# A change to a kernel

A Trainium2 kernel in raw Bass. Each change is traced through the code before it is run; then its result is given, and at the end why.

## The inputs

From the reference program:

~~~python
D_MODEL = 1024
BATCH = 1
SEQ = 256
DEPTH = 1
M_HEADS = 4
M_HEAD_DIM = 128
M_WIDTH = M_HEADS * M_HEAD_DIM
M_CHUNK = 128
CONV_WIDTH = 4
N_HEADS = 8
N_KV_GROUPS = 2
N_REP = N_HEADS // N_KV_GROUPS
N_HEAD_DIM = 64
N_WIDTH = N_HEADS * N_HEAD_DIM
N_KV_WIDTH = N_KV_GROUPS * N_HEAD_DIM
CMP_BLOCK = 32
CMP_STRIDE = 16
CMP_HIDDEN = 2 * N_HEAD_DIM
SEL_BLOCK = 64
SEL_TOPK = 16
WINDOW = 512
NSA_Q_BLOCK = 64
REL_BUCKETS = 32
REL_MAX_DIST = 1024
N_BRANCH = 2
BRANCH_WIDTH = 512
D_FF = -(-8 * D_MODEL // (3 * 256)) * 256
RMS_EPS = 1e-6
BIG = 1e9
IN_SIZES = (M_WIDTH, M_WIDTH, M_WIDTH, M_WIDTH, M_HEADS, M_HEADS,
            N_WIDTH, 6 * N_KV_WIDTH, 3 * N_HEADS, N_BRANCH * D_MODEL)
D_IN_TOTAL = sum(IN_SIZES)
MEM_LEN = 256
EPS = 1e-6
GLA_HEADS = 4
GLA_DK = D_MODEL // 8
GLA_DV = D_MODEL // 4
GLA_GATE_RANK = 16
GLA_GATE_TEMP = 16.0
GLA_CHUNK = 64
DSA_HEADS = 8
DSA_KV_HEADS = 2
DSA_HEAD_DIM = 128
IDX_HEADS = 8
IDX_DIM = 64
IDX_TOPK_MAX = 256
Q_BLOCK = 128
def setup_inputs(seed=0):
    out = dict(first_inputs(seed))
    for name, value in second_inputs(seed + 1).items():
        if name != "x":
            out[name + "_2"] = value
    return out
def setup_inputs(seed=0):
    import zlib
    import numpy as np
    out = dict(_drawn_inputs(seed))
    spreads = {}
    factors = {'g_mlstm_head': 5.229,
     'g_mem_2': 8.0,
     'b_gla_a2_2': 3.368,
     'gla_norm_2': 45.553,
     'dsa_q_norm_2': 38.992,
     'dsa_k_norm_2': 35.07,
     'idx_k_norm_2': 19.335,
     'mem_q_norm_2': 8.0,
     'mem_k_norm_2': 8.0,
     'b_r1_2': 64.0,
     'b_r2_2': 48.096,
     'g_ffn_2': 8.0}
    for name, (base, spread) in spreads.items():
        noise = np.random.default_rng([zlib.crc32(name.encode()), seed]).standard_normal(out[name].shape)
        drawn = base * np.exp(spread * noise) if base else spread * noise
        out[name] = jnp.asarray(drawn.astype(out[name].dtype))
    for name, factor in factors.items():
        out[name] = (out[name] * factor).astype(out[name].dtype)
    return out
~~~

## The kernel

This version passes the check below. Parts that the changes do not touch are left out, as marked.

~~~python
from contextlib import ExitStack
import math
import numpy as np
import concourse.bass as bass
from concourse import mybir
F32 = mybir.dt.float32
F32R = mybir.dt.float32r
ALU = mybir.AluOpType
ACT = mybir.ActivationFunctionType
AX = mybir.AxisListType
P = 128
T = 256
TT = T // P
# ... lines 14 to 16 left out
NEG = -1e30
SW = 256
RING = 3
MH, MD = 4, 128
NH, NG, ND = 8, 2, 64
NREP = NH // NG
CMP_BLOCK, CMP_STRIDE = 32, 16
NCMP = (T - CMP_BLOCK) // CMP_STRIDE + 1
CMP_PAIRS = CMP_BLOCK // 2
BUCKETS, MAX_DIST = 32, 1024
FF = -(-8 * D // (3 * 256)) * 256
M_W, N_W, N_KV = MH * MD, NH * ND, NG * ND
# ... lines 29 to 35 left out
GH, GK, GV, GRANK, GCHUNK = 4, 128, 256, 16, 64
GTEMP = 16.0
DH, DG, DD = 8, 2, 128
# ... lines 39 to 55 left out
MARK = -3e38
def bucket(dist):
    n = np.maximum(dist, 0)
    half = BUCKETS // 2
    nf = np.maximum(n, 1).astype(np.float32)
    large = half + (np.log(nf / np.float32(half)) / np.float32(math.log(MAX_DIST / half))
                    * np.float32(BUCKETS - half)).astype(np.int32)
    return np.where(n < half, n, np.minimum(large, BUCKETS - 1))
def one_hot(dist):
# ... lines 65 to 71 stand in the diff
    le = (i[:, None] <= i[None, :]).astype(f)
    same = (i[:, None] // GCHUNK == i[None, :] // GCHUNK).astype(f)
    after = (i[None, :] > i[:, None]).astype(f)
    t = np.arange(T)
    ends = np.arange(NCMP) * CMP_STRIDE + CMP_BLOCK - 1
    seen = (ends[None, :] <= t[:, None]).astype(f)
    return {
        "c_ident": np.eye(P, dtype=f),
        "c_tri": le,
        "c_tri64": le * same,
        "c_mask_after": after * f(NEG),
        "c_mask_before": after.T * f(-NEG),
# ... lines 84 to 90 stand in the diff
class Count:
    def __init__(self, sem, plan):
        self.sem, self.plan, self.n = sem, plan, 0
    def did(self, *step):
        self.n += 1
        self.plan[step] = self.n
        return self.sem, 1
    def done(self, *step):
        return self.sem, self.plan.get(step, 1)
def program(nc, dram, out, plan):
    ctx = ExitStack()
    first_ctx, second_ctx = ExitStack(), ExitStack()
    def sb(name, shape, dtype=F32, into=None):
# ... lines 104 to 108 left out
    def spread(ap, *dims):
        return bass.AP(tensor=ap.tensor, offset=ap.offset, ap=[list(ap.ap[0])] + [list(d) for d in dims])
    def along(ap, n):
        return spread(ap, (ap.ap[-1][0], ap.shape[-1]), (0, n))
# ... lines 113 to 121 left out
    cols = sb("cols", [P, 2, P])
# ... lines 123 to 131 left out
    bank = [ctx.enter_context(nc.psum_tensor(f"bank{b}", [P, 512], F32)) for b in range(8)]
# ... lines 133 to 138 left out
    ROW = {}
    for tile, vectors in enumerate(VECTORS):
        at = 0
        for name, n in vectors:
            ROW[name] = (tile, at)
            at += n
    NROWS = [sum(n for _, n in v) for v in VECTORS]
    def col(name, i=0):
        tile, at = ROW[name]
        return cols[:, tile, at + i:at + i + 1]
# ... lines 149 to 159 stand in the diff
    w_cmp2v = one("w_cmp2v", [P, ND])
    b_vo = one("b_vo", [P, 2 * M_W])
    b_small = one("b_small", [P, 8 + 3 * NH])
    b_vs = one("b_vs", [P, 2, N_KV])
    b_fg = one("b_fg", [P, MH])
    qk_pre = one("qk_pre", [P, 8, 3 + T])
    qk = one("qk", [P, 8, T])
# ... lines 167 to 169 left out
    gate_in = one("gate_in", [P, TT, 8 + 3 * NH])
    nsa_gate = one("nsa_gate", [P, TT, 3 * NH])
# ... lines 172 to 174 left out
    v_sw = one("v_sw", [P, 2, TT, N_KV])
# ... lines 176 to 204 left out
    vc = one("vc", [NCMP, NG, ND])
    lc = one("lc", [P, TT, NH, NCMP])
# ... lines 207 to 209 left out
    pcT = qk_pre[0:NCMP, :, :].rearrange("p a b -> p (a b)")[:, 0:TT * NH * P]\
        .rearrange("p (t h q) -> p t h q", t=TT, h=NH)
    lg = xn[:, :, :].rearrange("p t (h k) -> p t h k", h=NREP)
    mx = one("mx", [P, 2, NREP])
    sm = one("sm", [P, 2, NREP])
    aT = qk[:, :, :].rearrange("p (b t h) (i q) -> p b t (h i) q", b=2, t=TT, i=2)
    first_ctx.close()
    def two(name, shape, dtype=F32):
        return sb(name, shape, dtype, into=second_ctx)
# ... lines 219 to 250 left out
    mem = gv
# ... lines 252 to 279 left out
    pick = two("pick", [P, TT, T])
    smx = two("smx", [P, 2, 4])
    ssm = two("ssm", [P, 2, 4])
    probT = two("probT", [P, TT, 4, P])
    comb_all = gla_end[:, 0:NEXP * T].rearrange("p (e t) -> p e t", e=NEXP)
    second_ctx.close()
    loads = {n: sem("load_" + n) for n in ("x", "const", "rows", "rows2", "broadcast", "rel", "small", "cmp", "rev", "copies", "strip", "twice", "mem", "second",
# ... lines 287 to 291 left out
    setup_pe, setup_vec, setup_act, setup_pool = (count("setup_" + e) for e in ("pe", "vec", "act", "pool"))
# ... lines 293 to 295 left out
    ns_pe, ns_vec, ns_act = (count("nsa_" + e) for e in ("pe", "vec", "act"))
# ... lines 297 to 308 left out
    b2_pe, b2_vec, b2_act, b2_pool = (count("second_" + e) for e in ("pe", "vec", "act", "pool"))
# ... lines 310 to 321 left out
    SLAB, at = {}, 0
# ... lines 323 to 372 left out
    def split_slabs(pe, name, tokens, hi, lo, start, end):
        for j in range(start, end):
# ... lines 375 to 377 left out
            for n in range(2):
                for k in range(KT):
                    if name == "memkv" and j == 0 and n == 0:
                        x_parts_wait(pe, "mem", k)
# ... lines 382 to 394 left out
    def norm_scale(vec, name, src, dst=None):
# ... lines 396 to 405 left out
    def turn(pe, name, src, n, *ready):
        for w in ready:
            pe.wait_ge(*w)
        for k in range(n):
            for t in range(TT):
                at = (k % 2) * T + t * P
                ins = pe.transpose(bank[4 + k // 2][:, at:at + P], src[:, t, k * P:(k + 1) * P], ident[:, :])
            ins.then_inc(*norm_pe.did("turn", name, k))
    def turned(act, name, n, dst, gain):
        for k in range(n):
            act.wait_ge(*norm_pe.done("turn", name, k | 1 if k | 1 < n else k))
            act.activation(dst[:, k, :], bank[4 + k // 2][:, (k % 2) * T:(k % 2 + 1) * T], ACT.Copy,
                           scale=gain(k)).then_inc(*norm_act.did("gain", name, k))
    def attend(pe, name, logits, values, meanwhile):
# ... lines 420 to 426 stand in the diff
                    for i, (a, b) in enumerate(parts):
                        ins = pe.matmul(dst, a, b, start=(i == 0), stop=(i == len(parts) - 1))
            ins.then_inc(*b2_pe.did("lg", name, tt, g))
        put_logits(0)
        for n, (tt, g) in enumerate(units):
            if n + 1 < len(units):
# ... lines 433 to 435 left out
            if n:
                pe.wait_ge(*b2_act.done("probT", name, *units[n - 1], 0 if units[n - 1][0] == 0 and name != "mem" else 1))
            tiles = 2 if name == "mem" else tt + 1
            for kt in range(tiles):
# ... lines 440 to 442 left out
                ins.then_inc(*b2_pe.did("probT", name, tt, g, kt))
            pe.wait_ge(*b2_act.done("probT", name, tt, g, tiles - 1))
            if n:
                pe.wait_ge(*b2_act.done("o", name, *units[n - 1]))
            for dst, parts in values(tt, g):
                for i, (a, b) in enumerate(parts):
                    ins = pe.matmul(dst, a, b, start=(i == 0), stop=(i == len(parts) - 1))
            ins.then_inc(*b2_pe.did("o", name, tt, g))
    def attend_vec(vec, name, masked, meanwhile):
        units = [(tt, g) for tt in range(TT) for g in range(1 if name == "mem" else DG)]
        for n, (tt, g) in enumerate(units):
            K = T if name == "mem" else (tt + 1) * P
            hs = 512 // K
            l = lg[:, n % 2, :, 0:K]
# ... lines 457 to 477 stand in the diff
            meanwhile(n)
    def attend_act(act, name, store, meanwhile):
# ... lines 480 to 487 stand in the diff
                act.activation(probT[:, kt, :, :], bank[6 + kt][:, :].rearrange("p (h q) -> p h q", h=4), ACT.Copy)\
                   .then_inc(*b2_act.did("probT", name, tt, g, kt))
            act.wait_ge(*b2_pe.done("o", name, tt, g))
            store(tt, g)
    def norm_turn(pe, name, *ready):
        turn(pe, name, xn, KT, norm_vec.done("scale", name, TT - 1), *ready)
    def norm_gain(act, name, gain, dst):
        act.wait_ge(*setup_vec.done("cols", ROW[gain][0]))
        turned(act, name, KT, dst, lambda k: col(gain, k))
    def head_norm(vec, name, src, heads, size):
        flat = src.rearrange("p t n -> p (t n)")
# ... lines 499 to 502 left out
        vec.tensor_reduce(sums, s2.rearrange("p (n d) -> p n d", d=size), AX.X, ALU.add)\
           .then_inc(*norm_vec.did("sum", name))
        vec.wait_ge(*norm_vec.done("sum", name))
# ... lines 506 to 508 left out
        vec.tensor_tensor(grouped, grouped, along(sums, size), ALU.mult).then_inc(*norm_vec.did("scaled", name))
# ... lines 510 to 513 left out
    def units_load(sp, first, n, base, gate, up, down):
        def put(q, turn_, src, i=0):
# ... lines 516 to 520 left out
            dst = ring[:, s % RING, :, :]
            if turn_:
                dst = dst.rearrange("p (n a) c -> p n (a c)", n=2)
            sp.dma_start(dst, src).then_inc(slab_loaded[s % RING], 16)
        for q, src in enumerate((gate(0), up(0), gate(1))):
# ... lines 526 to 584 left out
    def x_parts(vec, name, src, hi, lo):
        for k in range(KT):
            vec.wait_ge(*norm_act.done("gain", name, k))
            vec.tensor_copy(hi[:, k, :], src[:, k, :]).then_inc(xT_hi_ready, 1)
# ... lines 589 to 597 left out
    def unit_lo(vec, first, base, q, i=0):
# ... lines 599 to 647 left out
    def row_load(eng, name, src, lo=0, hi=P):
        tile, at = ROW[name]
        n = src.shape[0]
        eng.dma_start(rows[at:at + n, tile, lo:hi], src).then_inc(loads["rows2" if tile else "rows"], 16)
# ... lines 652 to 655 left out
    def _(sp):
        sp.dma_start(x[:, :, :], dram["x"][0].rearrange("(t p) d -> p t d", p=P)).then_inc(loads["x"], 16)
# ... lines 658 to 670 left out
        tile, at = ROW["b_kv"]
        sp.dma_start(rows[at:at + 3, tile, :], vector_rows(b_in[C_KV:C_KV + 3 * N_KV])).then_inc(loads["rows"], 16)
        sp.dma_start(rows[at + 3:at + 4, tile, :], vector_rows(b_in[C_KV + 4 * N_KV:C_KV + 5 * N_KV]))\
            .then_inc(loads["rows"], 16)
# ... lines 675 to 678 left out
        for name, matrix, c, n in STREAM:
# ... lines 680 to 695 left out
            if name == "kv":
                sp.wait_ge(loads["rev"], 16)
                sp.dma_start(dram["rev_copies"], spread(dram["rev"], (0, P), (1, REV))).then_inc(loads["copies"], 16)
                sp.wait_ge(loads["copies"], 16)
                src = bass.AP(tensor=dram["rev_copies"].tensor, offset=P - 1,
                              ap=[[REV - 1, P], [P * REV, NH], [1, T]])
                sp.dma_start(strip[:, :, :], src).then_inc(loads["strip"], 16)
        sp.wait_ge(*b2_vec.done("y", 1))
        sp.wait_ge(*b2_act.done("y", 1))
        sp.dma_start(out.rearrange("z (t p) d -> p (z t) d", p=P), x[:, :, :]).then_inc(stored, 16)
        sp.wait_ge(stored, 16)
    @block.gpsimd
    def _(pool):
        pool.memset(ones[:, :], 1.0).then_inc(*setup_pool.did("ones"))
# ... lines 710 to 715 stand in the diff
        row_load(pool, "g_dk", vector_rows(dram["dsa_k_norm_2"][0]))
        for lo in (0, IDIM):
            row_load(pool, "g_ik", dram["idx_k_norm_2"], lo, lo + IDIM)
        row_load(pool, "g_mq", vector_rows(dram["mem_q_norm_2"][0]))
        row_load(pool, "g_mk", vector_rows(dram["mem_k_norm_2"][0]))
        row_load(pool, "g_gla", vector_rows(dram["gla_norm_2"][0]))
        row_load(pool, "b_gate", vector_rows(dram["b_gate_2"][0]))
        row_load(pool, "g_ffn2", vector_rows(dram["g_ffn_2"][0]))
        pool.wait_ge(*setup_pool.done("minus_half"))
# ... lines 725 to 728 left out
        for name in ("ffn", "mem", "final", "mix2"):
# ... lines 730 to 733 left out
    ROW_LOADS = (10, 11)
    @block.scalar
    def _(act):
        def load(dst, src, name):
            act.dma_start(dst, src).then_inc(loads[name], 16)
        for dst, name in ((ident, "c_ident"), (tri, "c_tri"), (tri64, "c_tri64"), (mask_after, "c_mask_after"),
                          (mask_before, "c_mask_before"), (causal, "c_causal")):
# ... lines 741 to 747 stand in the diff
        b_in = dram["b_in"][0]
        load(small[:, :, 0:8], weights("w_in", C_MI, 8), "small")
        load(small[:, :, 8:32], weights("w_in", C_NGATE, 3 * NH), "small")
        norm_gain(act, "mix", "g_mix", xT)
        load(g_fin[:, :], dram["g_final"].partition_broadcast(P), "g_fin")
        load(b_vo[:, :], b_in[C_MV:C_MI].partition_broadcast(P), "broadcast")
        load(b_small[:, 0:8], b_in[C_MI:C_NQ].partition_broadcast(P), "broadcast")
        load(b_small[:, 8:32], b_in[C_NGATE:C_MERGE].partition_broadcast(P), "broadcast")
        load(b_vs[:, 0, :], b_in[C_KV + 3 * N_KV:C_KV + 4 * N_KV].partition_broadcast(P), "broadcast")
        load(b_vs[:, 1, :], b_in[C_KV + 5 * N_KV:C_KV + 6 * N_KV].partition_broadcast(P), "broadcast")
        load(b_fg[:, :], dram["b_fgate"][0].partition_broadcast(P), "broadcast")
        for j in range(2):
            load(w_cmp1[:, j, :, :], dram["w_cmp1"][0, j].rearrange("(n p) h -> p n h", p=P), "cmp")
# ... lines 761 to 763 left out
        act.wait_ge(*setup_vec.done("rev"))
        load(dram["rev"], rev[:, :], "rev")
        for j in range(4):
            slab_out(act, "qk", j)
            for n in range(2):
                act.activation(qk_pre[:, 2 * j + n, 3:3 + T], half(SLAB["qk"] + j, n), ACT.Identity,
                               bias=col("b_qk", 2 * j + n)).then_inc(*half_read(SLAB["qk"] + j))
# ... lines 771 to 775 left out
        for j in range(2):
            bias = col("b_kv", j)
# ... lines 778 to 781 left out
        for j in range(2):
            slab_out(act, "kv", 1 + j)
            s = SLAB["kv"] + 1 + j
            bias = col("b_kv", 2 + j)
# ... lines 786 to 790 left out
        for dst, src in ((cmp_in[ND:P, :, 0, 0:T], cmp_in[0:ND, :, 0, 1:T + 1]),
                         (cmp_in[0:ND, :, 1, 1:T + 1], cmp_in[ND:P, :, 1, 0:T]),
                         (kT[ND:P, :, 0, :], kT[0:ND, :, 0, :]), (kT[0:ND, :, 1, :], kT[ND:P, :, 1, :])):
            act.dma_start(dst, src).then_inc(loads["twice"], 16)
# ... lines 795 to 797 left out
        act.activation(nsa_gate[:, :, :], gate_in[:, :, 8:32], ACT.Sigmoid).then_inc(*ns_act.did("gate"))
        act.wait_ge(*ml_vec.done("fa"))
        act.activation(fe[:, :, :], fa[:, :, :], ACT.Exp, scale=-1.0).then_inc(*ml_act.did("fe"))
        act.wait_ge(*ml_act.done("fe"))
        act.activation(fe[:, :, :], fe[:, :, :], ACT.Ln, bias=1.0).then_inc(*ml_act.did("ln"))
        def merge_gate(j):
            slab_out(act, "merge", j)
            for n in range(2):
                act.activation(mergeT[:, 2 * j + n, :], half(SLAB["merge"] + j, n), ACT.Sigmoid,
                               bias=col("b_merge", 2 * j + n)).then_inc(*half_read(SLAB["merge"] + j))
        merge_gate(0)
        merge_gate(1)
        act.wait_ge(*ns_pe.done("hid"))
        act.activation(hid_s[:, :, :], bank[4][:, 0:2 * NG * NCMP].rearrange("p (j n) -> p j n", j=2),
                       ACT.Sigmoid).then_inc(*ns_act.did("hid_s"))
        merge_gate(2)
        merge_gate(3)
        for c in range(TT):
            act.wait_ge(*ml_vec.done("yy", c))
            act.activation(yy[:, c, :, :], yy[:, c, :, :], ACT.Exp, scale=-1.0).then_inc(*ml_act.did("yy", c))
        act.wait_ge(*ml_vec.done("w_st"))
        act.activation(w_st[:, :, :], w_st[:, :, :], ACT.Exp).then_inc(*ml_act.did("w_st"))
        act.wait_ge(*ml_vec.done("em"))
        act.activation(em[:, :, :], em[:, :, :], ACT.Exp, scale=-1.0).then_inc(*ml_act.did("em"))
# ... lines 822 to 840 left out
        act.wait_ge(*ns_vec.done("lc"))
        act.activation(ec[:, :, :, :], lc[:, :, :, :], ACT.Exp).then_inc(*ns_act.did("ec"))
        merge_gate(7)
        for n, b in enumerate((7, 4, 5, 6)):
            act.wait_ge(*ns_pe.done("pcT", n))
            act.activation(pcT[:, n // 2, (n % 2) * 4:(n % 2) * 4 + 4, :],
                           bank[b][0:NCMP, :].rearrange("p (h q) -> p h q", h=4),
                           ACT.Copy).then_inc(*ns_act.did("pcT", n))
# ... lines 849 to 856 stand in the diff
                    act.wait_ge(*ns_pe.done("av", (u - 2) // 2))
                act.activation(aT[:, br, kt, :, :], bank[6 + kt][:, :].rearrange("p (h q) -> p h q", h=NREP),
                               ACT.Copy).then_inc(*ns_act.did("aT", u, kt))
            if br == 1 and g == 1:
                act.wait_ge(*ns_pe.done("av", u // 2))
                act.activation(ysT[:, 4:8, tt * P:tt * P + P],
                               bank[2 + tt][:, :].rearrange("p (h q) -> p h q", h=4),
                               ACT.Copy).then_inc(*ns_act.did("yT", tt))
        norm_square(act, "ffn", x, *all_out(SLAB["out"] + 3))
        load(mem[:, :, :], dram["mem_2"][0].rearrange("(t p) d -> p t d", p=P), "mem")
        load(b_r[:, 0:NGRP], dram["b_r1_2"][0].partition_broadcast(P), "second")
        load(b_r[:, NGRP:], dram["b_r2_2"][0].partition_broadcast(P), "second")
        load(iota4[:, :], dram["c_iota4"], "router")
# ... lines 870 to 940 left out
        def store_mem(tt, g):
            for b in range(2):
                act.activation(o_mT[:, 4 * b:4 * b + 4, tt * P:(tt + 1) * P],
                               bank[2 + b][:, :].rearrange("p (k q) -> p k q", k=4), ACT.Copy)\
                   .then_inc(*(b2_act.did("o", "mem", tt, g) if b else b2_act.did("o_", "mem", tt, g)))
# ... lines 946 to 951 left out
        act.activation(lz[:, :, :], lz[:, :, :], ACT.Exp, scale=-1.0).then_inc(*b2_act.did("lz"))
        act.wait_ge(*b2_act.done("lz"))
        act.activation(lz[:, :, :], lz[:, :, :], ACT.Ln, bias=1.0).then_inc(*b2_act.did("ln"))
        gvg_out(7, 8)
        for t in range(TT):
            act.wait_ge(*b2_pe.done("cum", t))
# ... lines 958 to 960 left out
        act.activation(ex[:, :, :], cum[:, :, :], ACT.Exp, scale=1 / GTEMP).then_inc(*b2_act.did("ex", 0))
        act.activation(ki[:, :, :], cum[:, :, :], ACT.Exp, scale=-1 / GTEMP).then_inc(*b2_act.did("ex", 1))
# ... lines 963 to 965 left out
        act.activation(ex[:, :, :], cum[:, :, :], ACT.Exp, scale=1 / GTEMP).then_inc(*b2_act.did("ex", 2))
        for t in range(TT):
            act.wait_ge(*b2_pe.done("ke_tok", t))
# ... lines 969 to 980 left out
        for t in range(TT):
            K = (t + 1) * P
            act.wait_ge(*b2_pe.done("idx", t))
            if t:
                act.wait_ge(*b2_vec.done("idx", 0, IH - 1))
            for b in range(4):
                odd, i = b % 2, 2 * (b // 2)
                src = bank[2 + b][:, :].rearrange("p (h k) -> p h k", h=2)[:, :, 0:K]
# ... lines 989 to 1007 left out
        act.activation(r_tmp[:, :, 0:NGRP], r_tmp[:, :, 0:NGRP], ACT.Exp).then_inc(*b2_act.did("g_exp"))
        act.wait_ge(*b2_vec.done("l2"))
        act.activation(r_s[:, 5, :], r_s[:, 4, :], ACT.Exp).then_inc(*b2_act.did("e_exp"))
        def shares():
            for n in range(8):
                act.wait_ge(*b2_pe.done("comb", n))
# ... lines 1014 to 1022 left out
    def _(vec):
        tt_, ts_, stt_ = vec.tensor_tensor, vec.tensor_scalar, vec.scalar_tensor_tensor
        def columns(tile):
            vec.wait_ge(*setup_pe.done("cols", tile))
            vec.tensor_copy(cols[:, tile, 0:NROWS[tile]], bank[2 + tile][:, 0:NROWS[tile]])\
               .then_inc(*setup_vec.did("cols", tile))
        norm_scale(vec, "mix", x)
# ... lines 1030 to 1039 stand in the diff
            vec.wait_ge(*setup_pool.done("pad"))
            for n in range(8):
                w = cols[:, ROW["conv"][0], ROW["conv"][1] + 8 * j + n:ROW["conv"][1] + 8 * j + n + 1]
                if j == 0:
                    ts_(qk[:, n, :], qk_pre[:, n, 0:T], w, None, ALU.mult).then_inc(*ml_vec.did("conv0", n))
                    continue
                vec.wait_ge(*ml_vec.done(f"conv{j - 1}", n))
                stt_(qk[:, n, :], qk_pre[:, n, j:j + T], w, qk[:, n, :], ALU.mult, ALU.add)\
                    .then_inc(*ml_vec.did(f"conv{j}" if j < 3 else "conv", n))
        vec.wait_ge(loads["broadcast"], 16 * 6)
        for j in range(4):
            slab_out(vec, "vo", j)
            s = SLAB["vo"] + j
            for t in range(TT):
                if j < 2:
                    dst = v1[:, t, 2 * j:2 * j + 2, 0:MD]
                    src = half(s, t).rearrange("p (h d) -> p h d", h=2)
                    b = b_vo[:, j * SW:(j + 1) * SW].rearrange("p (h d) -> p h d", h=2)
                else:
                    dst, src = sig_o[:, t, (j - 2) * SW:(j - 1) * SW], half(s, t)
                    b = b_vo[:, j * SW:(j + 1) * SW]
                tt_(dst, src, b, ALU.add).then_inc(*half_read(s))
            conv_tap(j)
        vec.wait_ge(*in1_pe.done("small"))
        tt_(gate_in[:, :, :], bank[4][:, 0:64].rearrange("p (t n) -> p t n", t=TT),
            spread(b_small[:, :], (0, TT), (1, 32)), ALU.add).then_inc(*in1_vec.did("gate_in"))
# ... lines 1066 to 1075 left out
        for j in range(2):
            s = SLAB["kv"] + 1 + j
            other_half(vec, s)
            tt_(v_sw[:, j, :, :], half(s, 1).rearrange("p (t n) -> p t n", t=TT),
                spread(b_vs[:, j, :], (0, TT), (1, N_KV)), ALU.add).then_inc(*half_read(s))
# ... lines 1081 to 1085 left out
        vec.wait_ge(loads["twice"], 16 * 4)
        for j in range(2):
            for g in range(NG):
                blocks = spread(cmp_in[:, j, g, 1:], (2, CMP_PAIRS), (CMP_STRIDE, NCMP))
                tile, at = ROW["pe"]
# ... lines 1091 to 1093 left out
        stt_(lf[:, :, :], fz[:, :, :], 0.0, fe[:, :, :], ALU.min, ALU.subtract).then_inc(*ml_vec.did("lf"))
        vec.wait_ge(*ns_act.done("hid_s"))
        tt_(hid[:, :, :], hid_s[:, :, :], bank[4][:, 0:2 * NG * NCMP].rearrange("p (j n) -> p j n", j=2), ALU.mult)\
            .then_inc(*ns_vec.did("hid"))
        vec.wait_ge(*ns_pe.done("kcT"))
        vec.tensor_copy(kcT[:, :], bank[5][:, 0:NG * NCMP]).then_inc(*ns_vec.did("kcT"))
        vec.tensor_copy(vc[:, :, :], bank[5][0:NCMP, 128:128 + NG * ND].rearrange("p (g d) -> p g d", g=NG))\
           .then_inc(*ns_vec.did("vc"))
# ... lines 1102 to 1105 left out
        tt_(cc[:, :, :], gate_in[:, :, 0:4], bc[:, 0, :, :], ALU.subtract).then_inc(*ml_vec.did("cc"))
        for c in range(TT):
            vec.wait_ge(*ml_pe.done("crow", c))
            row = bank[5 + c][:, :].rearrange("p (h j) -> p h j", h=MH)
            if c == 0:
                vec.tensor_reduce(cx[:, :], row, AX.X, ALU.max).then_inc(*ml_vec.did("cx"))
            tt_(yy[:, c, :, :], row, spread(mask_after[:, :], (0, MH), (1, P)), ALU.add)\
                .then_inc(*ml_vec.did("masked", c))
        for c in range(TT):
            vec.wait_ge(*ml_vec.done("masked", c))
            vec.tensor_reduce(cm[:, c, :], yy[:, c, :, :], AX.X, ALU.max).then_inc(*ml_vec.did("cm", c))
        vec.wait_ge(*ml_vec.done("cm", 1))
        stt_(m1[:, :], cx[:, :], 0.0, bc[:, 1, 0, :], ALU.max, ALU.add).then_inc(*ml_vec.did("m1"))
        ts_(mm[:, 0, :], cm[:, 0, :], 0.0, None, ALU.max).then_inc(*ml_vec.did("mm", 0))
# ... lines 1120 to 1123 left out
        tt_(w_st[:, 0, :], w_st[:, 0, :], m1[:, :], ALU.subtract).then_inc(*ml_vec.did("a0m"))
        tt_(w_st[:, 1, :], m1[:, :], mm[:, 1, :], ALU.subtract).then_inc(*ml_vec.did("s_inter"))
        ts_(w_st[:, 2, :], m1[:, :], 0.0, None, ALU.mult).then_inc(*ml_vec.did("w_st"))
# ... lines 1127 to 1139 left out
        tt_(wv[:, :, :], v1[:, 0, :, :], along(w_st[:, 0, :], MD + 1), ALU.mult).then_inc(*ml_vec.did("wv"))
# ... lines 1141 to 1156 left out
        for c in range(TT):
            tt_(hn[:, c, :, :], hh[:, c, :, 0:MD], along(den[:, c, :], MD), ALU.mult).then_inc(*ml_vec.did("hn", c))
# ... lines 1159 to 1161 left out
        for c in range(TT):
            vec.wait_ge(*ml_vec.done("hsq", c))
            vec.tensor_reduce(den[:, c, :], hsq[:, c, :, :], AX.X, ALU.add).then_inc(*ml_vec.did("ssq", c))
        vec.wait_ge(*ml_vec.done("ssq", 1))
        ts_(den[:, :, :], den[:, :, :], 1.0 / MD, EPS, ALU.mult, ALU.add).then_inc(*ml_vec.did("var"))
        vec.wait_ge(*ml_pool.done("root"))
        for c in range(TT):
            tt_(hn[:, c, :, :], hn[:, c, :, :], along(den[:, c, :], MD), ALU.mult).then_inc(*ml_vec.did("hn2", c))
        vec.wait_ge(*ml_act.done("sig_o"))
        for c in range(TT):
# ... lines 1172 to 1183 stand in the diff
        vec.wait_ge(*ns_vec.done("mc"))
        flat = lc[:, :, :, :].rearrange("p t h c -> p (t h) c")
        tt_(flat, flat, along(mc[:, :, :].rearrange("p t h -> p (t h)"), NCMP), ALU.subtract)\
            .then_inc(*ns_vec.did("lc"))
        vec.wait_ge(*ns_act.done("ec"))
        for t in range(TT):
            tt_(ec[:, t, :, :], ec[:, t, :, :], spread(seen[:, t, :], (0, NH), (1, NCMP)), ALU.mult)\
                .then_inc(*ns_vec.did("ec_", t))
        vec.wait_ge(*ns_vec.done("ec_", 1))
        vec.tensor_reduce(sc[:, :, :], ec[:, :, :, :], AX.X, ALU.add).then_inc(*ns_vec.did("sc"))
        vec.wait_ge(*ns_vec.done("sc"))
        ts_(sc[:, :, :], sc[:, :, :], 1e-30, None, ALU.max).then_inc(*ns_vec.did("sc1"))
        vec.wait_ge(*ns_vec.done("sc1"))
        vec.reciprocal(sc[:, :, :], sc[:, :, :]).then_inc(*ns_vec.did("sc2"))
        vec.wait_ge(*ns_vec.done("sc2"))
        vec.wait_ge(*ns_act.done("gate"))
        gates = nsa_gate[:, :, :].rearrange("p t (h b) -> p t h b", b=3)
        tt_(sc[:, :, :], sc[:, :, :], gates[:, :, :, 0], ALU.mult).then_inc(*ns_vec.did("sc3"))
        vec.wait_ge(*ns_vec.done("sc3"))
# ... lines 1203 to 1228 stand in the diff
                gates[:, tt, g * NREP:(g + 1) * NREP, 1 + br].rearrange("p (i o) -> p o i", o=2), ALU.mult)\
                .then_inc(*ns_vec.did("gs", u))
            vec.wait_ge(*ns_vec.done("gs", u))
            tt_(l, l, along(sm[:, u % 2, :], K), ALU.mult).then_inc(*ns_vec.did("p", u))
        evicted(vec, SLAB["merge"] + 7)
        for j in range(4):
            slab_out(vec, "branch", j)
# ... lines 1236 to 1267 left out
        vec.wait_ge(loads["g_fin"], 16)
# ... lines 1269 to 1298 left out
        def branch_out(branch, j):
# ... lines 1300 to 1303 left out
            for n in range(2):
                dst = hT[:, n, :] if branch else mergedT[:, 2 * j + n, :]
                tt_(dst, half(o_s, n), gated[:, n, :], ALU.mult).then_inc(*half_read(o_s))
            if branch:
                vec.wait_ge(bank_read[BANKED[o_s] % 2], 2 * (BANKED[o_s] // 2 + 1))
                for n in range(2):
                    dst = mergedT[:, 2 * j + n, :]
# ... lines 1311 to 1313 left out
        vec.wait_ge(*b2_pe.done("a_low"))
        vec.tensor_copy(a_low[:, :], bank[4][0:GRANK, 0:T]).then_inc(*b2_vec.did("a_low"))
        vec.wait_ge(loads["second"], 16 * 4)
        for t in range(TT):
            vec.wait_ge(*b2_pe.done("la", t))
# ... lines 1319 to 1323 left out
        stt_(fl, fl, 0.0, fz_, ALU.min, ALU.subtract).then_inc(*b2_vec.did("la"))
# ... lines 1325 to 1350 left out
        for n in range(3):
# ... lines 1352 to 1354 left out
            for h in range(GH):
                src = bank[2 + 2 * n + h // 2][:, (h % 2) * GV:(h % 2 + 1) * GV]
                step = b2_vec.did("state", n) if h == GH - 1 else b2_vec.did("state_", n, h)
# ... lines 1358 to 1390 left out
        ts_(s16[:, 0, 0:TT], s16[:, 0, 0:TT], 1.0 / IDIM, EPS, ALU.mult, ALU.add).then_inc(*norm_vec.did("mean", "ik"))
# ... lines 1392 to 1396 left out
        ts_(ikw[:, :, IDIM:], ikw[:, :, IDIM:], IH ** -0.5 * IDIM ** -0.5, None, ALU.mult).then_inc(*b2_vec.did("iw"))
        vec.wait_ge(*b2_vec.done("iw"))
        for t in range(TT):
            K = (t + 1) * P
            vec.wait_ge(*b2_act.done("relu", t))
            for h in range(IH):
                w = ikw[:, t, IDIM + h:IDIM + h + 1]
                if h == 0:
                    ts_(score[:, t, 0:K], relu[:, h, 0:K], w, None, ALU.mult).then_inc(*b2_vec.did("idx", t, h))
# ... lines 1406 to 1409 left out
        for t in range(TT):
            K = (t + 1) * P
# ... lines 1412 to 1415 left out
            for r in range(TOPK // 8):
                vec.max(best[:, t, :], sc_).then_inc(*b2_vec.did("max", t, r))
                vec.wait_ge(*b2_vec.done("max", t, r))
                vec.match_replace(sc_, best[:, t, :], sc_, MARK).then_inc(*b2_vec.did("match", t, r))
                vec.wait_ge(*b2_vec.done("match", t, r))
            ts_(pick[:, t, 0:K], sc_, MARK, NEG, ALU.not_equal, ALU.mult).then_inc(*b2_vec.did("picked", t))
            vec.wait_ge(*b2_vec.done("picked", t))
            tt_(pick[:, t, 0:K], pick[:, t, 0:K], mask, ALU.min).then_inc(*b2_vec.did("pick", t))
            branch_out(0, 2 + t)
        vec.wait_ge(*b2_vec.done("pick", 1))
# ... lines 1426 to 1445 left out
        vec.wait_ge(*b2_pe.done("router"))
        vec.wait_ge(loads["router"], 16 * 3)
# ... lines 1448 to 1457 left out
        tt_(r_tmp[:, :, 0:NGRP], group, along(r_s[:, 0, :], NGRP), ALU.subtract).then_inc(*b2_vec.did("rl"))
# ... lines 1459 to 1468 left out
        tt_(r_s[:, 4, :], r_s[:, 3, :], r_s[:, 2, :], ALU.subtract).then_inc(*b2_vec.did("l2"))
# ... lines 1470 to 1477 left out
        for t in range(TT):
            tt_(comb[:, t, :].rearrange("p (g e) -> p g e", g=NGRP), along(r_one[:, 0, t, :], PERG),
                spread(r_el[:, t, :], (0, NGRP), (1, PERG)), ALU.mult).then_inc(*b2_vec.did("comb", t))
# ... lines 1481 to 1486 left out
    def _(pe):
        mm_ = pe.matmul
        pe.wait_ge(loads["const"], 16 * 6)
        def columns(tile):
            n = NROWS[tile]
            pe.wait_ge(loads["rows2" if tile else "rows"], 16 * ROW_LOADS[tile])
            pe.transpose(bank[2 + tile][:, 0:n], rows[0:n, tile, :], ident[0:n, 0:n])\
# ... lines 1494 to 1508 stand in the diff
        slabs(pe, "qk", slab_rows, xT)
        slabs(pe, "vo", slab_tokens, xT)
        pe.wait_ge(loads["small"], 32)
        for t in range(TT):
            for k in range(KT):
                ins = mm_(bank[4][:, t * 32:(t + 1) * 32], xT[:, k, t * P:(t + 1) * P], small[:, k, 0:32],
# ... lines 1515 to 1531 left out
        pe.wait_ge(loads["cmp"], 16 * 5)
# ... lines 1533 to 1539 left out
        ins.then_inc(*ns_pe.did("hid"))
# ... lines 1541 to 1547 left out
        ins.then_inc(*ns_pe.did("kcT"))
        pe.wait_ge(*setup_pool.done("ones"))
# ... lines 1550 to 1561 left out
        pe.wait_ge(*ns_vec.done("vc"))
# ... lines 1563 to 1569 left out
        for c in range(TT):
            pe.wait_ge(*ml_vec.done("masked", c))
# ... lines 1572 to 1609 left out
        for k in range(4):
            for t in range(TT):
                at = (k % 2) * T + t * P
# ... lines 1613 to 1617 left out
        pe.wait_ge(*ns_vec.done("vc"))
        for t in range(TT):
            for h in range(NH):
                lo, at = ND * (h % 2), (t * NREP + h // 2) * NCMP
                ins = mm_(bank[6 + h % 2][:, at:at + NCMP], nqT[lo:lo + ND, h // 2, t * P:(t + 1) * P],
                          kcT[lo:lo + ND, (h // NREP) * NCMP:(h // NREP + 1) * NCMP], start=True, stop=True)
        ins.then_inc(*ns_pe.did("lc"))
# ... lines 1625 to 1627 left out
        for n, b in enumerate((7, 4, 5, 6)):
            for i in range(4):
                ins = pe.transpose(bank[b][0:NCMP, i * P:(i + 1) * P], ec[:, n // 2, (n % 2) * 4 + i, :], ident[:, :])
            ins.then_inc(*ns_pe.did("pcT", n))
        pe.wait_ge(*ns_act.done("pcT", 3))
        pe.wait_ge(loads["twice"], 16 * 4)
        evicted(pe, SLAB["kv"] + 2)
        def logits(u):
# ... lines 1636 to 1642 stand in the diff
                    ins = mm_(bank[4 + odd][:, i * K:(i + 1) * K],
                              nqT[odd * ND:(odd + 1) * ND, h // 2, tt * P:(tt + 1) * P],
                              kT[odd * ND:(odd + 1) * ND, br, g, 0:K], start=True, stop=True)
            ins.then_inc(*ns_pe.did("lg", u))
        logits(0)
        for u in range(8):
            tt, g, br = u // 4, u // 2 % 2, u % 2
            if u < 7:
                logits(u + 1)
            pe.wait_ge(*ns_vec.done("p", u))
            for kt in range(tt + 1):
                if u and kt <= (u - 1) // 4:
                    pe.wait_ge(*ns_act.done("aT", u - 1, kt))
                for i in range(NREP):
                    ins = pe.transpose(bank[6 + kt][:, i * P:(i + 1) * P], lg[:, u % 2, i, kt * P:(kt + 1) * P],
                                       ident[:, :])
# ... lines 1659 to 1671 stand in the diff
            s = SLAB["branch"] + j
            pe.wait_ge(slab_loaded[s % RING], 16 * (s // RING + 1))
            if j >= 2:
                pe.wait_ge(*mix_vec.done("n", j - 2))
            for z in range(2):
                for n in range(2):
                    for k in range(4):
                        ins = mm_(bank[4 + 2 * (j % 2) + z][:, n * T:(n + 1) * T],
# ... lines 1680 to 1712 left out
        pe.wait_ge(loads["narrow"], 16 * 2)
        pe.wait_ge(*b2_act.done("o", "mem", 1, 0))
        for k in range(KT):
            ins = mm_(bank[4][0:GRANK, 0:T], small[:, k, 0:GRANK], xT[:, k, :], start=(k == 0), stop=(k == KT - 1))
        ins.then_inc(*b2_pe.did("a_low"))
        slabs(pe, "gvg", slab_tokens, xT, 6, 7)
        pe.wait_ge(*b2_vec.done("a_low"))
        pe.wait_ge(loads["second"], 16 * 4)
        for t in range(TT):
            mm_(bank[5 + t][:, :], a_low[:, t * P:(t + 1) * P], w_a2[:, :], start=True, stop=True)\
                .then_inc(*b2_pe.did("la", t))
        slabs(pe, "gvg", slab_tokens, xT, 7, 8)
        pe.wait_ge(*b2_vec.done("la"))
        for t in range(TT):
# ... lines 1727 to 1729 left out
            ins.then_inc(*b2_pe.did("cum", t))
# ... lines 1731 to 1734 left out
        for t in range(TT):
# ... lines 1736 to 1738 left out
            ins.then_inc(*b2_pe.did("att", t))
        slabs(pe, "dq", slab_tokens, xT, 2, 3)
        pe.wait_ge(*b2_vec.done("ke"))
        for t in range(TT):
            for h in range(GH):
                ins = pe.transpose(bank[6 + t][:, h * P:(h + 1) * P], gqk[:, GH + h, t * P:(t + 1) * P], ident[:, :])
            ins.then_inc(*b2_pe.did("ke_tok", t))
# ... lines 1746 to 1749 left out
        for n in range(3):
# ... lines 1751 to 1755 left out
            ins.then_inc(*b2_pe.did("state", n))
        slabs(pe, "dkv", slab_tokens, xT, 0, 1)
        pe.wait_ge(*b2_vec.done("state", 2))
        for t in range(TT):
            for h in range(GH):
                dst = bank[4 + 2 * t + h // 2][:, (h % 2) * GV:(h % 2 + 1) * GV]
                mm_(dst, att[:, t, h, :], gv[:, t, h * GV:(h + 1) * GV], start=True, stop=False,
                    skip_group_check=True)
                for c in range(2):
                    n = 2 * t + c
                    if n:
                        mm_(dst[c * GCHUNK:(c + 1) * GCHUNK, :], gqk[:, h, n * GCHUNK:(n + 1) * GCHUNK],
                            state[:, n - 1, h, :], start=False, stop=(c == 1), skip_group_check=True)\
                            .then_inc(*b2_pe.did("o", t, h, c))
# ... lines 1770 to 1791 left out
        for t in range(TT):
            K = (t + 1) * P
# ... lines 1794 to 1838 left out
def kernel(**inputs):
# ... lines 1840 to 1844 left out
    for _ in range(2):
        nc = bacc.Bacc("TRN2", target_bir_lowering=False, num_devices=1)
        dram = {name: nc.dram_tensor("in_" + name, a.shape, mybir.dt.from_np(a.dtype), kind="ExternalInput").ap()
                for name, a in arrays.items()}
        dram["rev"] = nc.dram_tensor("rev_rows", [NH, REV], F32, kind="Internal").ap()
        dram["rev_copies"] = nc.dram_tensor("rev_copies", [NH, P, REV], F32, kind="Internal").ap()
# ... lines 1851 to 1854 left out
~~~

## The check

Each version is built for the chip and then run in the instruction-level simulator with its race detector on. The run must end, and the outputs must be finite and agree with the reference within bounds. A version can fail by a data race, a semaphore race, a deadlock, NaN or inf, wrong values, a read of memory that it has not written, or a refusal by the build. The simulator fills memory that was never written with NaN and refuses most reads of bytes that still belong to an earlier tile. The race detector takes semaphore waits and drains, with what follows from them, as order. Queue order serves between TensorE's matmuls and transposes, except in the row-tile case below; on another engine it does not order a compute instruction's write after an earlier compute instruction's read, whatever the distance. It also counts as data races, when nothing orders them, two engines on one PSUM bank and 32-partition quadrant, reads included; two matmuls from different row tiles of one tiling mode into one bank and quadrant; and two Pool instructions in which different Q7 cores both read or both write the same 16 partitions, the cores being counted from each operand's start partition. A wait on an engine's compute instruction covers its earlier compute instructions. Most reads of SBUF or PSUM bytes last written under another tensor's name are refused, padding included.

## Change 1, to the kernel above

~~~diff
--- before.py
+++ after.py
@@ -65,7 +65,7 @@
     rows = np.where(dist < 0, BUCKETS, bucket(dist))
     return (np.arange(BUCKETS + 1)[:, None] == rows[None, :]).astype(np.float32)
 REV = T + P
-OH_CMP0 = T - 1
+CMP_SEEN = [(P * (t + 1) - CMP_BLOCK) // CMP_STRIDE + 1 for t in range(TT)]
 def constants():
     i = np.arange(P)
     f = np.float32
@@ -84,7 +84,6 @@
         "c_causal": np.concatenate([np.zeros((P, P), f), after * f(NEG)], axis=1),
         "c_seen": seen.reshape(TT, P, NCMP).transpose(1, 0, 2).copy(),
         "c_oh_rev": one_hot(T - 1 - np.arange(REV)),
-        "c_oh_cmp": one_hot(np.arange(2 * T) - OH_CMP0),
         "c_neg": np.full((1, NH), NEG, f),
         "c_iota4": np.broadcast_to(np.arange(4, dtype=f), (P, 4)).copy(),
     }
@@ -149,11 +148,9 @@
     def one(name, shape, dtype=F32):
         return sb(name, shape, dtype, into=first_ctx)
     oh_rev = one("oh_rev", [BUCKETS + 1, REV])
-    oh_cmp = one("oh_cmp", [BUCKETS + 1, 2 * T])
     rel = one("rel", [BUCKETS + 1, NH])
     rev = one("rev", [NH, REV])
     strip = one("strip", [P, NH, T])
-    cmp_bias = one("cmp_bias", [P, TT, NCMP, NH])
     seen = one("seen", [P, TT, NCMP])
     w_cmp1 = one("w_cmp1_sb", [P, 2, CMP_PAIRS, P])
     w_cmp2k = one("w_cmp2k", [P, 2, ND])
@@ -420,7 +417,9 @@
         units = [(tt, g) for tt in range(TT) for g in range(1 if name == "mem" else DG)]
         def put_logits(n):
             tt, g = units[n]
-            if n:
+            if n and name == "mem":
+                pe.wait_ge(*b2_act.done("exp", name, *units[n - 1]))
+            elif n:
                 pe.wait_ge(*b2_vec.done("lg", name, *units[n - 1]))
             for group in logits(tt, g):
                 for dst, parts in group:
@@ -457,21 +456,21 @@
             if n >= 2:
                 vec.wait_ge(*b2_pe.done("probT", name, *units[n - 2], units[n - 2][0] if name != "mem" else 1))
             vec.wait_ge(*b2_pe.done("lg", name, tt, g))
+            top = smx[:, n % 2, :]
             for b in range(4 // hs):
                 src = bank[4 + b][:, :].rearrange("p (h k) -> p h k", h=hs)
-                dst = lg[:, n % 2, b * hs:(b + 1) * hs, 0:K]
                 step = b2_vec.did("lg", name, tt, g) if b == 4 // hs - 1 else b2_vec.did("lg_", name, tt, g, b)
-                if masked:
-                    vec.tensor_tensor(dst, src, spread(pick[:, tt, 0:K], (0, hs), (1, K)), ALU.add).then_inc(*step)
-                else:
-                    vec.tensor_copy(dst, src).then_inc(*step)
+                if not masked:
+                    vec.tensor_reduce(top[:, b * hs:(b + 1) * hs], src, AX.X, ALU.max).then_inc(*step)
+                    continue
+                for i in range(hs):
+                    h = b * hs + i
+                    vec.tensor_tensor_reduce(lg[:, n % 2, h, 0:K], src[:, i, :], pick[:, tt, 0:K], 1.0, MARK,
+                                             ALU.add, ALU.max, top[:, h:h + 1])\
+                       .then_inc(*(step if i == hs - 1 else b2_vec.did("lg_", name, tt, g, b, i)))
             vec.wait_ge(*b2_vec.done("lg", name, tt, g))
-            vec.tensor_reduce(smx[:, n % 2, :], l, AX.X, ALU.max).then_inc(*b2_vec.did("mx", name, tt, g))
-            vec.wait_ge(*b2_vec.done("mx", name, tt, g))
-            vec.tensor_tensor(l, l, along(smx[:, n % 2, :], K), ALU.subtract).then_inc(*b2_vec.did("shift", name, tt, g))
+            vec.tensor_scalar(top, top, -1.0, None, ALU.mult).then_inc(*b2_vec.did("mx", name, tt, g))
             vec.wait_ge(*b2_act.done("exp", name, tt, g))
-            vec.tensor_reduce(ssm[:, n % 2, :], l, AX.X, ALU.add).then_inc(*b2_vec.did("sum", name, tt, g))
-            vec.wait_ge(*b2_vec.done("sum", name, tt, g))
             vec.reciprocal(ssm[:, n % 2, :], ssm[:, n % 2, :]).then_inc(*b2_vec.did("rs", name, tt, g))
             vec.wait_ge(*b2_vec.done("rs", name, tt, g))
             vec.tensor_tensor(l, l, along(ssm[:, n % 2, :], K), ALU.mult).then_inc(*b2_vec.did("p", name, tt, g))
@@ -480,8 +479,14 @@
         units = [(tt, g) for tt in range(TT) for g in range(1 if name == "mem" else DG)]
         for n, (tt, g) in enumerate(units):
             K = T if name == "mem" else (tt + 1) * P
-            act.wait_ge(*b2_vec.done("shift", name, tt, g))
-            act.activation(lg[:, n % 2, :, 0:K], lg[:, n % 2, :, 0:K], ACT.Exp).then_inc(*b2_act.did("exp", name, tt, g))
+            act.wait_ge(*b2_vec.done("mx", name, tt, g))
+            if n >= 2:
+                act.wait_ge(*b2_pe.done("probT", name, *units[n - 2], units[n - 2][0] if name != "mem" else 1))
+            for h in range(4):
+                src = bank[4 + h // 2][:, (h % 2) * T:(h % 2 + 1) * T] if name == "mem" else lg[:, n % 2, h, 0:K]
+                act.activation(lg[:, n % 2, h, 0:K], src, ACT.Exp, bias=smx[:, n % 2, h:h + 1],
+                               accum_out=ssm[:, n % 2, h:h + 1])\
+                   .then_inc(*(b2_act.did("exp", name, tt, g) if h == 3 else b2_act.did("exp_", name, tt, g, h)))
             meanwhile(n)
             for kt in range(K // P):
                 act.wait_ge(*b2_pe.done("probT", name, tt, g, kt))
@@ -710,6 +715,7 @@
         pool.memset(minus_half[:, :], -0.5).then_inc(*setup_pool.did("minus_half"))
         pool.memset(qk_pre[:, :, 0:3], 0.0).then_inc(*setup_pool.did("pad"))
         pool.memset(v1[:, :, :, MD:MD + 1], 1.0).then_inc(*setup_pool.did("ones_v"))
+        pool.memset(lc[:, 0, :, CMP_SEEN[0]:], NEG).then_inc(*setup_pool.did("unseen"))
         row_load(pool, "g_mix2", vector_rows(dram["g_mix_2"][0]))
         row_load(pool, "g_mem", vector_rows(dram["g_mem_2"][0]))
         row_load(pool, "g_dq", vector_rows(dram["dsa_q_norm_2"][0]))
@@ -741,7 +747,6 @@
             load(dst[:, :], dram[name], "const")
         norm_square(act, "mix", x, (loads["x"], 16))
         load(oh_rev[:, :], dram["c_oh_rev"], "rel")
-        load(oh_cmp[:, :], dram["c_oh_cmp"], "rel")
         load(rel[0:BUCKETS, :], dram["rel_bias"], "rel")
         load(rel[BUCKETS:BUCKETS + 1, :], dram["c_neg"], "rel")
         load(seen[:, :, :], dram["c_seen"], "rel")
@@ -849,8 +854,11 @@
         for u in range(8):
             tt, g, br = u // 4, u // 2 % 2, u % 2
             K = (tt + 1) * P
-            act.wait_ge(*ns_vec.done("shift", u))
-            act.activation(lg[:, u % 2, :, 0:K], lg[:, u % 2, :, 0:K], ACT.Exp).then_inc(*ns_act.did("exp", u))
+            act.wait_ge(*ns_vec.done("mx", u))
+            for n in range(NREP):
+                act.activation(lg[:, u % 2, n, 0:K], lg[:, u % 2, n, 0:K], ACT.Exp, bias=mx[:, u % 2, n:n + 1],
+                               accum_out=sm[:, u % 2, n:n + 1])\
+                   .then_inc(*(ns_act.did("exp", u) if n == NREP - 1 else ns_act.did("exp_", u, n)))
             for kt in range(tt + 1):
                 act.wait_ge(*ns_pe.done("aT", u, kt))
                 if kt == 0 and u >= 2:
@@ -1030,10 +1038,6 @@
         columns(0)
         vec.wait_ge(*setup_pe.done("rev"))
         vec.tensor_copy(rev[:, :], bank[3][0:NH, 0:REV]).then_inc(*setup_vec.did("rev"))
-        vec.wait_ge(*setup_pe.done("cmp_bias"))
-        vec.tensor_copy(cmp_bias[:, :, :, :],
-                        bank[2][:, 0:TT * NCMP * NH].rearrange("p (t c h) -> p t c h", t=TT, c=NCMP))\
-           .then_inc(*setup_vec.did("cmp_bias"))
         columns(1)
         def conv_tap(j):
             evicted(vec, SLAB["qk"] + 3)
@@ -1172,12 +1176,16 @@
             vec.wait_ge(*ml_vec.done("hn2", c))
             tt_(hn[:, c, :, :], hn[:, c, :, :], sig_o[:, c, :].rearrange("p (h d) -> p h d", h=MH), ALU.mult)\
                 .then_inc(*ml_vec.did("ym", c))
+        vec.wait_ge(loads["strip"], 16)
+        vec.wait_ge(*setup_pool.done("unseen"))
         vec.wait_ge(*ns_pe.done("lc"))
         for t in range(TT):
+            n, at = CMP_SEEN[t], T - (t + 1) * P + CMP_BLOCK - 1
             for odd in range(2):
-                tt_(lc[:, t, odd::2, :],
-                    bank[6 + odd][:, t * NREP * NCMP:(t + 1) * NREP * NCMP].rearrange("p (h c) -> p h c", h=NREP),
-                    cmp_bias[:, t, :, odd::2].rearrange("p c h -> p h c"), ALU.add)\
+                tt_(lc[:, t, odd::2, 0:n],
+                    bank[6 + odd][:, t * NREP * NCMP:(t + 1) * NREP * NCMP]
+                    .rearrange("p (h c) -> p h c", h=NREP)[:, :, 0:n],
+                    strip[:, odd::2, at:at + (n - 1) * CMP_STRIDE + 1:CMP_STRIDE], ALU.add)\
                     .then_inc(*ns_vec.did("lc_", t, odd))
         vec.wait_ge(*ns_vec.done("lc_", 1, 1))
         vec.tensor_reduce(mc[:, :, :], lc[:, :, :, :], AX.X, ALU.max).then_inc(*ns_vec.did("mc"))
@@ -1203,26 +1211,23 @@
         flat = ec[:, :, :, :].rearrange("p t h c -> p (t h) c")
         tt_(flat, flat, along(sc[:, :, :].rearrange("p t h -> p (t h)"), NCMP), ALU.mult)\
             .then_inc(*ns_vec.did("pc"))
-        vec.wait_ge(loads["strip"], 16)
         for u in range(8):
             tt, g, br = u // 4, u // 2 % 2, u % 2
             K = (tt + 1) * P
             l = lg[:, u % 2, :, 0:K]
             if u >= 2:
                 vec.wait_ge(*ns_pe.done("aT", u - 2, (u - 2) // 4))
+            vec.wait_ge(*ns_pe.done("lg", u))
             for odd in range(2):
-                vec.wait_ge(*ns_pe.done("lg", u))
-                tt_(lg[:, u % 2, 2 * odd:2 * odd + 2, 0:K],
-                    bank[4 + odd][:, 0:2 * K].rearrange("p (h k) -> p h k", h=2),
-                    strip[:, g * NREP + odd:(g + 1) * NREP:2, T - K:T], ALU.add)\
-                    .then_inc(*ns_vec.did("lg", u, odd))
-            vec.wait_ge(*ns_vec.done("lg", u, 1))
-            vec.tensor_reduce(mx[:, u % 2, :], l, AX.X, ALU.max).then_inc(*ns_vec.did("mx", u))
-            vec.wait_ge(*ns_vec.done("mx", u))
-            tt_(l, l, along(mx[:, u % 2, :], K), ALU.subtract).then_inc(*ns_vec.did("shift", u))
+                for i in range(2):
+                    n = 2 * odd + i
+                    vec.tensor_tensor_reduce(lg[:, u % 2, n, 0:K], bank[4 + odd][:, i * K:(i + 1) * K],
+                                             strip[:, g * NREP + 2 * i + odd, T - K:T], 1.0, MARK, ALU.add, ALU.max,
+                                             mx[:, u % 2, n:n + 1])\
+                       .then_inc(*(ns_vec.did("lg", u) if n == 3 else ns_vec.did("lg_", u, n)))
+            vec.wait_ge(*ns_vec.done("lg", u))
+            ts_(mx[:, u % 2, :], mx[:, u % 2, :], -1.0, None, ALU.mult).then_inc(*ns_vec.did("mx", u))
             vec.wait_ge(*ns_act.done("exp", u))
-            vec.tensor_reduce(sm[:, u % 2, :], l, AX.X, ALU.add).then_inc(*ns_vec.did("sm", u))
-            vec.wait_ge(*ns_vec.done("sm", u))
             vec.reciprocal(sm[:, u % 2, :], sm[:, u % 2, :]).then_inc(*ns_vec.did("rs", u))
             vec.wait_ge(*ns_vec.done("rs", u))
             tt_(sm[:, u % 2, :].rearrange("p (o i) -> p o i", o=2), sm[:, u % 2, :].rearrange("p (o i) -> p o i", o=2),
@@ -1494,15 +1499,8 @@
               .then_inc(*setup_pe.did("cols", tile))
         columns(0)
         norm_turn(pe, "mix")
-        pe.wait_ge(loads["rel"], 16 * 5)
+        pe.wait_ge(loads["rel"], 16 * 4)
         mm_(bank[3][0:NH, 0:REV], rel[:, :], oh_rev[:, :], start=True, stop=True).then_inc(*setup_pe.did("rev"))
-        pe.wait_ge(*setup_vec.done("cols", 0))
-        for t in range(TT):
-            for c in range(NCMP):
-                at = OH_CMP0 + t * P - CMP_STRIDE * c - (CMP_BLOCK - 1)
-                n = (t * NCMP + c) * NH
-                ins = mm_(bank[2][:, n:n + NH], oh_cmp[:, at:at + P], rel[:, :], start=True, stop=True)
-        ins.then_inc(*setup_pe.did("cmp_bias"))
         pe.wait_ge(*setup_vec.done("rev"))
         columns(1)
         pe.wait_ge(*norm_act.done("gain", "mix", KT - 1))
@@ -1636,7 +1634,7 @@
             tt, g, br = u // 4, u // 2 % 2, u % 2
             K = (tt + 1) * P
             if u:
-                pe.wait_ge(*ns_vec.done("lg", u - 1, 1))
+                pe.wait_ge(*ns_vec.done("lg", u - 1))
             for i in range(2):
                 for odd in range(2):
                     h = g * NREP + 2 * i + odd
@@ -1659,13 +1657,14 @@
                 ins.then_inc(*ns_pe.did("aT", u, kt))
             if br == 1:
                 pe.wait_ge(*ns_act.done("aT", u, tt))
+                dst = [bank[2 + tt][odd * ND:(odd + 1) * ND, g * T:(g + 1) * T] for odd in range(2)]
                 for odd in range(2):
-                    dst = bank[2 + tt][odd * ND:(odd + 1) * ND, g * T:(g + 1) * T]
-                    mm_(dst, vc[:, g, :], pcT[:, tt, g * NREP + odd:(g + 1) * NREP:2, :], start=True, stop=False)
-                    for b in range(2):
-                        for kt in range(tt + 1):
-                            ins = mm_(dst, v_sw[:, b, kt, g * ND:(g + 1) * ND], aT[:, b, kt, 2 * odd:2 * odd + 2, :],
-                                      start=False, stop=(b == 1 and kt == tt))
+                    mm_(dst[odd], vc[:, g, :], pcT[:, tt, g * NREP + odd:(g + 1) * NREP:2, :], start=True, stop=False)
+                for b in range(2):
+                    for kt in range(tt + 1):
+                        for odd in range(2):
+                            ins = mm_(dst[odd], v_sw[:, b, kt, g * ND:(g + 1) * ND],
+                                      aT[:, b, kt, 2 * odd:2 * odd + 2, :], start=False, stop=(b == 1 and kt == tt))
                 ins.then_inc(*ns_pe.did("av", u // 2))
         pe.wait_ge(*ns_act.done("yT", 1))
         for j in range(4):
~~~

### Trace

1. The diff in order.
- Constants: `OH_CMP0` and `c_oh_cmp` go; `CMP_SEEN` comes.
- Buffers `oh_cmp`, `cmp_bias` go.
- `attend`: for "mem" the PE wait before new logits moves from vec "lg" to act "exp".
- `attend_vec`: unmasked units reduce straight from banks 4 and 5 into `smx`; masked units use `tensor_tensor_reduce` per head into `lg` and `smx`; shift and sum go.
- `attend_act`: four Exp per unit with bias `smx`, `accum_out` `ssm`, source PSUM for "mem".
- Pool: memset of part of `lc`.
- Act: one "rel" load fewer; NSA Exp per head with `mx` and `sm`.
- Vec: the `cmp_bias` copy goes; `lc` takes bias from `strip`; the strip wait moves up; the NSA logits become fused.
- PE: the rel count 5 becomes 4, `cmp_bias` matmuls go, the "lg" wait loses its index, the "av" matmuls are interleaved over `odd`.

2. Does `strip` hold the compressed bias? The load gives `strip[p,h,j]` = rev column 127-p+j, hence distance 255-(127-p+j) = 128+p-j. With t=0, n=7 and at=159, column j=159+16c gives p-31-16c. With t=1, n=15, at=31: 128+p-31-16c. Both equal t*128+p-(16c+31). The last columns are 159+96=255 and 31+224=255, inside T=256. `odd::2` gives 4 heads on every operand. Values agree.

3. The unseen part: t=0, c=7 has distance at most 127-31-112=-16, so it was masked before as well. A logit plus -1e30 rounds to -1e30 in fp32, so the max is unchanged, and `seen` zeroes those terms. The memset writes [P, 8, 8] of `lc`; vec writes columns 0:7 of t=0 and all of t=1, disjoint bytes. The vector queue waits `setup_pool.done("unseen")` before the reduce. Every byte has a writer.

4. The strip wait before `lc`: SP issues the strip load at "kv" of the stream, needing only the rev load. PE reaches "lc" after the kv work, so the moved wait adds no visible cycle.

5. Load count: oh_rev, rel, c_neg and seen make 4, and PE waits 64. Removed waits: `setup_vec.done("cols", 0)` protected bank 2. PE next waits `setup_vec.done("rev")`, and the rev copy follows columns(0) on vec, which covers that read. `columns(1)` writes bank 3 after the same wait. Closed.

6. NSA loop, u=0: heads n=0..3 map to bank[4+odd] columns i*K and strip head g*4+2i+odd, the old mapping. The increments are written `(ns_vec.did("lg", u) if n == 3 else ns_vec.did("lg_", u, n))`, so the number for "lg" is taken at the fourth instruction. The wait on it covers all four. Negation then "mx" lets act run; `sm` is overwritten at u=2 only after "mx" 2, which follows vec's reads of `sm` for u=0. `lg` slot reuse has the wait on "aT" u-2. At u=7 the last pair follows the same pattern. One PSUM operand per instruction, so the operands are legal.

7. "av" matmuls: dst[0] is partitions 0-63, dst[1] 64-127, so the groups lie in different quadrants. The Trainium skill's PSUM page scopes the written-bits clear to the written quadrants, so interleaving leaves both sums intact.

8. "mem" units: K=256, hs=2. For b=0 the increment is "lg_", for b=1 it is "lg", one reduce each, so the numbering is in order. Act reads banks 4 and 5 only after vec "mx", which covers vec's reads; PE rewrites only after "exp". Vec waits "exp" before the reciprocal. The accumulated `ssm` columns are all written by h=0..3. Ordered.

9. Masked units: is the number for "lg" taken at the right instruction? The line
`step = b2_vec.did("lg", name, tt, g) if b == 4 // hs - 1 else b2_vec.did("lg_", name, tt, g, b)`
stands before the inner loop, and `did` advances `self.n` at once. The inner loop then calls
`b2_vec.did("lg_", name, tt, g, b, i)` for i < hs-1.
Take tt=0: K=128, hs=4, b=0. Let the counter be N. `step` records plan["lg"] = N+1. i=0 records N+2, i=1 N+3, i=2 N+4; i=3 uses the saved `step`, which is only (sem, 1). The semaphore rises by one per completed instruction, so after head 0 it is N+1, and after head 3 it is N+4.

10. `vec.wait_ge(*b2_vec.done("lg", name, tt, g))` therefore waits for N+1 and is met when head 0 is complete. The next instruction, `tensor_scalar(top, top, -1.0, ...)`, reads and rewrites top[:, 0:4], while columns 1 to 3 come from instructions whose completion nothing awaited. The skill's Vector page states that a same-engine read after write is not safe without a semaphore, naming exactly a small statistic read by the following op. The latest writer, head 3, directly precedes it.

11. Other users of the same number: PE's `pe.wait_ge(*b2_vec.done("lg", name, *units[n - 1]))` lets the next unit's matmuls into bank 4 while heads 1 to 3 may still be reading it. For tt=1, hs=2: b=0 takes two numbers, b=1 records "lg" at N+3, and heads 2 and 3 complete at N+3 and N+4, so head 3 is again uncovered, with bank 5. "mx" is numbered after N+4, so act itself is covered; that does not help the negation.

12. Does the masked branch run? The call is in left-out lines, yet `pick` is built with masks for this branch and `attend_vec` keeps a `masked` parameter used beside the unmasked "mem". The retained masked branch is the only printed reader of `pick`. Semaphore totals stay one per instruction, so no later wait hangs, and a single engine increments the semaphore in order.

13. Weighing: shifted addresses of the first-phase buffers cannot be checked from the printed lines, and the NSA and "mem" paths close. The early "lg" number is certain on every schedule: the negation is unordered with the last head's accumulator write, and PE with the bank reads. The forecast is a data race in the masked attention.

Verdict before the run: it fails with a data race (chance of passing: 4 in 100).

### Result

The version failed with a data race.

~~~text
RaceCondition: Single-core race (core 0)
READ(smx) without proper synchronization with prior op WRITE(smx) which is DVE instruction #555, but this READ is only synchronized with DVE instructions through #554.
Prior Instruction I-2103 : DVE TENSOR_TENSOR_REDUCE_ADD_MAX out=[dt.float32@xn_set+256:[[2048, 128], [1, 128]], dt.float32@smx_set+1:[[8, 128], [1, 1]]] in=[dt.float32@bank4_set+128:[[512, 128], [1, 128]], dt.float32@pick_set:[[512, 128], [1, 128]], -300000000000000000000000000000000000000, 1] isa_opcode=174 verify=True op_name=TENSOR_TENSOR_REDUCE_ADD_MAX rd1_en=True subdim=0 shape=CustomDveShape.TTSS imm2=0.0 row=1 perf_max=0 stateful=False 
Current Instruction I-2107 : DVE TensorScalarPtr wait:S[second_vec]>=110 out=[dt.float32@smx_set:[[8, 128], [1, 4]]] in=[dt.float32@smx_set:[[8, 128], [1, 4]], -1] op0=AluOpType.mult reverse0=False op1=AluOpType.bypass reverse1=False apply_transpose=False is_tensor_scalar_addr=False is_scalar_tensor_tensor=False is_tensor_tensor_scan=False negate_second_output=False  update:S[second_vec]++1
~~~

## Trying a fix

Steps 9 and 10 found this fault. In the message, the wait for 110 is met by head 0, #554. I-2103, #555, is head 1: it reads `bank4_set+128` and writes `smx_set+1`. I-2107 is the negation. Taking the "lg" number at head 3 also closes step 11.

~~~diff
--- before.py
+++ after.py
@@ -460,6 +460,6 @@
             for b in range(4 // hs):
                 src = bank[4 + b][:, :].rearrange("p (h k) -> p h k", h=hs)
-                step = b2_vec.did("lg", name, tt, g) if b == 4 // hs - 1 else b2_vec.did("lg_", name, tt, g, b)
                 if not masked:
+                    step = b2_vec.did("lg", name, tt, g) if b == 4 // hs - 1 else b2_vec.did("lg_", name, tt, g, b)
                     vec.tensor_reduce(top[:, b * hs:(b + 1) * hs], src, AX.X, ALU.max).then_inc(*step)
                     continue
@@ -468,5 +468,5 @@
                     vec.tensor_tensor_reduce(lg[:, n % 2, h, 0:K], src[:, i, :], pick[:, tt, 0:K], 1.0, MARK,
                                              ALU.add, ALU.max, top[:, h:h + 1])\
-                       .then_inc(*(step if i == hs - 1 else b2_vec.did("lg_", name, tt, g, b, i)))
+                       .then_inc(*(b2_vec.did("lg", name, tt, g) if h == 3 else b2_vec.did("lg_", name, tt, g, h)))
             vec.wait_ge(*b2_vec.done("lg", name, tt, g))
             vec.tensor_scalar(top, top, -1.0, None, ALU.mult).then_inc(*b2_vec.did("mx", name, tt, g))
~~~

Each masked head now takes its number as it is issued, and head 3 takes "lg". The negation and PE's next logits therefore wait for all four heads, for K=128 and K=256 alike. Increments stay one per instruction, so no total changes, and the unmasked branch keeps its order. The remaining risk is a later race or wrong values that the early stop hid; the printed waits on `lg`, `smx` and `ssm` close. Chance of passing: 86 in 100.

The patched version passed the check.

The run confirms the repair under this check; the patched version was not run on a chip. The patch cures the fault: in the masked branch "lg" now belongs to head 3, so the negation and PE's next logits wait for every head. The moved `step` line changes nothing for unmasked units. No part of the change is given up. Step 11's early admission of PE was never reported by a run of its own.

## Why change 1 failed

The deciding rule is the check's: on the Vector engine, queue position alone does not order a read after an earlier write. Without a drain, the semaphore waits, with what follows from them, must cover the last writer.

Before the change, each number was drawn for the one instruction that followed at once. The reduce waited for "lg", which belonged to the last of them.

A chip may be exposed too. The Trainium skill's Vector page measured stale same-engine reads directly after the writer, which is head 3's position here. The early "lg" also admits PE's next logits into a bank that a later head may still be reading, and such an overlap is a hardware collision by the PSUM page (neither was run on a chip).

The trace in hindsight. The forecast before the first run was right, and steps 9 and 10 decided it. One clause of step 12 is false: the masked branch is not the only printed reader of `pick`, since `tt_(pick[:, t, 0:K], pick[:, t, 0:K], mask, ALU.min)` reads it too. The forecast does not rest on that clause. Step 13 picks the last head's write, while the message names head 1; both are uncovered by the same wait. Step 12 could only infer that the masked branch runs, since the call is in left-out lines; `pick_set` in the message settles that. Step 4 says that the strip load needs only the rev load, but SP also waits for `loads["copies"]`, its own copy of the rev rows; no cycle follows from that wait. Step 11's second fault, PE entering banks 4 and 5 early, comes from the same number and is absent from the patched version. That version's pass also settles step 13's open doubt about moved buffers, for this check.

To carry over. When one instruction becomes several and a counter numbers them at the call, check that the number others wait for is reached only when the last of the instructions they need has completed. Drawing each number as its instruction is issued keeps names and completions in step.
